# A change to a kernel

A Trainium2 kernel in Tile for eight cores. Each change is traced through the code before it is run; then its result is given, and at the end why.

## The inputs

From the reference program:

~~~python
D_MODEL = 1024
BATCH = 1
SEQ = 1024
DEPTH = 1
DEC_BATCH = 1
DEC_SEQ = 1024
PAST_LEN = 128
HEAD_DIM = 64
A_GROUPS = ((128, 1), (512, 4), (2048, 16))
A_HEADS_PER_GROUP = 4
A_HEADS = A_HEADS_PER_GROUP * len(A_GROUPS)
A_WIDTH = A_HEADS * HEAD_DIM
A_OUT = A_HEADS_PER_GROUP * HEAD_DIM
A_QBLOCK = 64
B_HEADS = 8
B_WIDTH = B_HEADS * HEAD_DIM
GRID_W = 64
NA_ROWS = 8
NA_COLS = 16
NA_QROWS = 8
NA_QCOLS = 16
ROPE_THETA = 500000.0
ROPE_DIMS = HEAD_DIM // 4
D_FF = 4 * D_MODEL
IN_COLS = 3 * A_WIDTH + 3 * B_WIDTH + 2 * D_MODEL
LN_EPS = 1e-5
DEEPNORM_ALPHA = (2.0 * DEPTH) ** 0.25
DEEPNORM_BETA = (8.0 * DEPTH) ** -0.25
NEG_INF = -1e30
kernel_name = "hybrid_dilated_neighbourhood_encoder"
_drawn_inputs = setup_float32
def setup_float32(seed: int = 0) -> dict:
    key = jax.random.key(0)
    ks = jax.random.split(key, 16)
    def nrm(k, shape, scale):
        return jax.random.normal(k, shape, jnp.float32) * scale
    return {
        'x_prompt': nrm(ks[0], (BATCH, SEQ, D_MODEL), 1.0),
        'x_sample': nrm(ks[1], (DEC_BATCH, DEC_SEQ, D_MODEL), 1.0),
        'w_in': nrm(ks[2], (DEPTH, D_MODEL, IN_COLS), D_MODEL ** -0.5),
        'b_gate': nrm(ks[3], (DEPTH, 2, D_MODEL), 0.1),
        'w_branch_a': nrm(ks[4], (DEPTH, A_OUT, D_MODEL), A_OUT ** -0.5),
        'w_branch_b': nrm(ks[5], (DEPTH, B_WIDTH, D_MODEL), B_WIDTH ** -0.5),
        'w_out': nrm(ks[6], (DEPTH, D_MODEL, D_MODEL), DEEPNORM_BETA * D_MODEL ** -0.5),
        'rel_pos_bias': nrm(ks[7], (DEPTH, B_HEADS, 2 * NA_ROWS - 1, 2 * NA_COLS - 1), 0.1),
        'ln1_g': 1.0 + nrm(ks[8], (DEPTH, D_MODEL), 0.02),
        'ln1_b': nrm(ks[9], (DEPTH, D_MODEL), 0.02),
        'w_ff1': nrm(ks[10], (DEPTH, D_MODEL, D_FF), D_MODEL ** -0.5),
        'b_ff1': nrm(ks[11], (DEPTH, D_FF), 0.02),
        'w_ff2': nrm(ks[12], (DEPTH, D_FF, D_MODEL), DEEPNORM_BETA * D_FF ** -0.5),
        'b_ff2': nrm(ks[13], (DEPTH, D_MODEL), 0.02),
        'ln2_g': 1.0 + nrm(ks[14], (DEPTH, D_MODEL), 0.02),
        'ln2_b': nrm(ks[15], (DEPTH, D_MODEL), 0.02),
    }
def setup_float32(seed=0):
    import zlib
    import numpy as np
    out = dict(_drawn_inputs(seed))
    spreads = {}
    factors = {'b_gate': 25.655,
     'rel_pos_bias': 8.0,
     'ln1_g': 7.681,
     'ln1_b': 7.326,
     'b_ff1': 19.572,
     'b_ff2': 120.487,
     'ln2_g': 24.19,
     'ln2_b': 23.892}
    for name, (base, spread) in spreads.items():
        noise = np.random.default_rng([zlib.crc32(name.encode()), seed]).standard_normal(out[name].shape)
        drawn = base * np.exp(spread * noise) if base else spread * noise
        out[name] = jnp.asarray(drawn.astype(out[name].dtype))
    for name, factor in factors.items():
        out[name] = (out[name] * factor).astype(out[name].dtype)
    return out
def setup_inputs():
    return {k: jnp.asarray(v).astype(jnp.bfloat16) for k, v in setup_float32(0).items()}
~~~

## The kernel

This version passes the check below.

~~~python
import numpy as np
import concourse.bass as bass
from concourse import mybir
from concourse.kernels.custom_comms.operand import get_peer_info
from concourse.libnrt import PhysicalAddress, logical_to_physical_core_id
BF = mybir.dt.bfloat16
F32 = mybir.dt.float32
ACT = mybir.ActivationFunctionType
ALU = mybir.AluOpType
NEG = -1e30
ALPHA = 2.0 ** 0.25
EPS = 1e-5
RG = [list(range(8))]
PW = 48
FA = 102
def input_shard_spec():
    return {}
def _np_bf16(a):
    import ml_dtypes
    return np.ascontiguousarray(np.asarray(a, dtype=np.float32).astype(ml_dtypes.bfloat16))
CCOLS = [(0, 23), (8, 31), (24, 31), (40, 24)]
CLO = [8, 0, 0, 0]
def _consts():
    half = 8
    inv = 500000.0 ** (-np.arange(half, dtype=np.float64) / half)
    ang = np.arange(1024, dtype=np.float64)[None, :] * inv[:, None]
    C = np.concatenate([np.cos(ang), np.cos(ang)], 0)
    S = np.concatenate([-np.sin(ang), np.sin(ang)], 0)
    rope = np.concatenate([C, S], 1)
    ident = np.eye(128)
    p = np.arange(128)[:, None]
    kk = np.arange(256)[None, :]
    m0 = np.where(np.abs(kk - 64 - p) <= 64, 0, NEG)
    m1a = np.where(np.abs(kk - p) <= 64, 0, NEG)
    m1b = np.where(np.abs(kk - 128 - p) <= 64, 0, NEG)
    k1 = np.arange(128)[None, :]
    m2 = np.where((k1 % 2) == (p % 2), 0, NEG)
    small = np.concatenate([ident, m0, m1a, m1b, m2, ident[::-1]], 1)
    mb = []
    for Rr in range(2):
        for Cc in range(4):
            r = 8 * Rr + p // 16
            c = 16 * Cc + p % 16
            c0, n = CCOLS[Cc]
            kr = (4 * Rr + np.arange(12))[None, :, None]
            kc = (c0 + np.arange(n))[None, None, :]
            wr = np.clip(r - 4, 0, 8)[:, :, None]
            wc = np.clip(c - 8, 0, 48)[:, :, None]
            ok = (kr >= wr) & (kr < wr + 8) & (kc >= wc) & (kc < wc + 16)
            mb.append(np.where(ok, 0, NEG).reshape(128, -1))
    maskb = np.concatenate(mb, 1)
    return _np_bf16(rope), _np_bf16(small), _np_bf16(maskb)
def kernel(tc, ins, outs):
    nc = tc.nc
    rope_c, small_c, maskb_c = _consts()
    rope_d = nc.inline_tensor(rope_c, name="rope_c")
    small_d = nc.inline_tensor(small_c, name="small_c")
    maskb_d = nc.inline_tensor(maskb_c, name="maskb_c")
    TB = maskb_c.shape[1]
    win = ins["w_in"][0].rearrange("(k p) f -> p k f", p=128)
    stgA = nc.dram_tensor("stgA", [1024, FA], F32)
    stgB = nc.dram_tensor("stgB", [1024, 128], BF)
    vbd = nc.dram_tensor("vbd", [1024, 192], BF)
    rpbd = nc.dram_tensor("rpbd", [2, 24 * PW], BF)
    from contextlib import ExitStack
    es = ExitStack()
    with es:
        P = es.enter_context(tc.tile_pool(name="persist", bufs=1))
        PS = es.enter_context(tc.tile_pool(name="ps", bufs=1, space=bass.MemoryType.PSUM))
        def ps_mm(shape, dt=F32):
            return PS.tile(shape, dt, tag="mm", name="mm", bufs=3)
        def ps_s(shape, dt=F32):
            return PS.tile(shape, dt, tag="s", name="s", bufs=2)
        def ps_t(shape, dt=BF):
            return PS.tile(shape, dt, tag="t", name="t", bufs=3)
        def ps_v(shape, dt=F32):
            return PS.tile(shape, dt, tag="t", name="t", bufs=3)
        small = P.tile([128, 1152], BF, name="small")
        xown = P.tile([128, 2, 1024], BF, name="xown")
        vecs = P.tile([128, 64], F32, name="vecs")
        hb = P.tile([128, 16], F32, name="hb")
        halfc = P.tile([128, 1], F32, name="halfc")
        nc.gpsimd.memset(halfc[:], -0.5)
        x1T = P.tile([128, 8, 256], BF, name="x1T")
        ident = small[:, 0:128]
        m0 = small[:, 128:384]
        m1 = [small[:, 384:640], small[:, 640:896]]
        m2 = small[:, 896:1024]
        J = small[:, 1024:1152]
        M = es.enter_context(tc.tile_pool(name="mid", bufs=1))
        KB = 1024
        wout = M.tile([128, 8, 1024], BF, name="wout", offset=0)
        mergedT = M.tile([128, 8, 256], BF, name="mergedT", offset=16 * KB)
        wbr = M.tile([128, 6, 1024], BF, name="wbr", offset=20 * KB)
        attnT = M.tile([128, 6, 256], BF, name="attnT", offset=32 * KB)
        sg = M.tile([128, 8, 512], BF, name="sg", offset=35 * KB)
        E = ExitStack()
        EP = E.enter_context(tc.tile_pool(name="early", bufs=1))
        WX = E.enter_context(tc.tile_pool(name="wgx", bufs=1))
        E1 = ExitStack()
        EA = E1.enter_context(tc.tile_pool(name="early1", bufs=1, side="right"))
        xT = EA.tile([128, 8, 1024], BF, name="xT")
        wqkv = EA.tile([128, 8, 960], BF, name="wqkv")
        rope = EA.tile([128, 2048], BF, name="rope")
        maskb = EA.tile([128, TB], BF, name="maskb")
        Eb = EA.tile([128, 2, 16 * PW], BF, name="Eb")
        Er = EA.tile([128, 2, 16 * PW], BF, name="Er")
        rp = EA.tile([2, 24, PW], BF, name="rp")
        vBn = EA.tile([128, 8, 192], BF, name="vBn")
        xoT = EP.tile([128, 8, 256], BF, name="xoT")
        Tb = EP.tile([128, 2, TB], BF, name="Tb")
        vecr = EP.tile([64, 128], BF, name="vecr")
        q01 = EP.tile([128, 1024], BF, name="q01")
        kz = [EP.tile([128, 1024], BF, tag=f"u{g}", name=f"kz{g}", bufs=1) for g in range(2)]
        q2 = EP.tile([128, 1024], BF, name="q2")
        k2 = EP.tile([128, 1024], BF, name="k2")
        qB = EP.tile([128, 1024], BF, name="qB")
        kBz = [EP.tile([128, 1024], BF, name=f"kBz{h}") for h in range(2)]
        nc.gpsimd.memset(kz[0][64:128, :], 0.0)
        nc.gpsimd.memset(kz[1][0:64, :], 0.0)
        nc.gpsimd.memset(q2[64:128, :], 0.0)
        nc.gpsimd.memset(k2[64:128, :], 0.0)
        nc.gpsimd.memset(kBz[0][64:128, :], 0.0)
        nc.gpsimd.memset(kBz[1][0:64, :], 0.0)
        vg0 = EP.tile([128, 9, 64], BF, name="vg0")
        vg1 = EP.tile([128, 8, 64], BF, name="vg1")
        vg2 = EP.tile([128, 8, 64], BF, name="vg2")
        vB = [EP.tile([128, 128], BF, name=f"vB{i}") for i in range(16)]
        oA = [EP.tile([128, 8, 34], F32, name=f"oA{g}") for g in range(3)]
        oB = EP.tile([128, 8, 128], BF, name="oB")
        got = {}
        def et(shape, dt, tag, bufs=2):
            return EP.tile(shape, dt, tag=tag, name=tag, bufs=bufs)
        es.enter_context(tc.manual_schedule(engines={mybir.EngineType.SP, mybir.EngineType.PE, mybir.EngineType.DVE, mybir.EngineType.Activation}))
        warm = EP.tile([128, 512], BF, name="warm")
        nc.vector.memset(warm[:], 0.0)
        pws = [ps_s([128, 512]) for _ in range(2)]
        for n in range(13):
            nc.tensor.matmul(pws[n > 6][:], warm[:, 0:128], warm[:], start=True, stop=True)
        woken = EP.tile([128, 1], F32, name="woken")
        nc.vector.memset(rp[:], 0.0)
        nc.vector.memset(rope[:, 0:1024], 1.0)
        nc.vector.memset(rope[:, 1024:2048], 0.0)
        pid = nc.partition_id()
        j = pid % 4
        nc.gpsimd.dma_start(rp[:, 4:19, 8:39], ins["rel_pos_bias"][0, bass.ds(j * 2, 2), :, :])
        nc.gpsimd.dma_start(rpbd[:, :], rp[:].rearrange("h a b -> h (a b)"))
        def ldx(*bounds):
            with tc.If(pid < 4) as br:
                for lo, hi in zip(bounds, bounds[1:]):
                    nc.sync.dma_start_transpose(out=xT[:, :, lo:hi], in_=ins["x_prompt"][0, lo:hi, :])
            with br.Else():
                for lo, hi in zip(bounds, bounds[1:]):
                    nc.sync.dma_start_transpose(out=xT[:, :, lo:hi], in_=ins["x_sample"][0, lo:hi, :])
        def ldq(a, off, n, step, w, eng=nc.sync):
            for i in range(n):
                eng.dma_start(wqkv[:, :, a + i * w:a + (i + 1) * w], win[:, :, bass.ds(j * w + off + i * step, w)])
        if True:
            ldq(0, 0, 2, 256, 64)
            nc.scalar.copy(woken[:], pws[0][:, 0:1])
            ldq(128, 768, 2, 256, 64, nc.scalar)
            ldx(0, 256)
            ldx(256, 384, 512)
            ldq(256, 512, 2, 768, 64)
            for p0 in (0, 64):
                nc.sync.dma_start(rope[p0:p0 + 16, :], rope_d[:, :])
            ldq(768, 2048, 1, 256, 64)
            ldq(832, 3328, 1, 512, 128)
            ldx(512, 768, 1024)
            ldq(640, 1536, 1, 256, 64)
            nc.sync.dma_start(small[:], small_d[:, :])
            ldq(704, 1792, 1, 256, 64)
            ldq(384, 2304, 2, 512, 128)
            for s, nm in enumerate(("x_prompt", "x_sample")):
                nc.sync.dma_start_transpose(out=xoT[:, :, s * 128:(s + 1) * 128], in_=ins[nm][0, bass.ds(pid * 128, 128), :])
            nc.sync.dma_start(xown[:, 0, :], ins["x_prompt"][0, bass.ds(pid * 128, 128), :])
            nc.sync.dma_start(xown[:, 1, :], ins["x_sample"][0, bass.ds(pid * 128, 128), :])
            nc.sync.dma_start(vecr[0:16, :], ins["b_gate"][0].rearrange("g (k p) -> (g k) p", p=128))
            nc.sync.dma_start(vecr[16:24, :], ins["ln1_g"][0].rearrange("(k p) -> k p", p=128))
            nc.sync.dma_start(vecr[24:32, :], ins["ln1_b"][0].rearrange("(k p) -> k p", p=128))
            nc.sync.dma_start(vecr[32:64, :], ins["b_ff1"][0].rearrange("(k p) -> k p", p=128))
            nc.sync.dma_start(maskb[:], maskb_d[:, :])
            for h in range(2):
                src = bass.AP(rpbd, h * 24 * PW, [[PW, 8], [1, 16], [1, 16 * PW]])
                nc.sync.dma_start(Er[:, h, :], src)
            wg = [WX.tile([128, 2048], BF, name=f"wg{k}", offset=k * 4 * KB) for k in range(8)]
            def ldg(*ks):
                for k in ks:
                    nc.sync.dma_start(wg[k][:], win[:, k, 3840:5888])
            ldg(0)
        def proj1(hf, jobs, parts=((0, 512),)):
            pss = [ps_mm([128, 512]) for _ in jobs]
            for c, (lo, w) in enumerate(parts):
                for ps, (a, evac) in zip(pss, jobs):
                    for k in range(8):
                        nc.tensor.matmul(ps[:, lo:lo + w], wqkv[:, k, a:a + 128], xT[:, k, hf * 512 + lo:hf * 512 + lo + w],
                                         start=(k == 0), stop=(k == 7))
                        if k == 4:
                            flush()
                    if c == len(parts) - 1:
                        evac(ps, hf)
        pend = []
        filling = []
        exchanged = []
        def flush():
            while pend:
                pend.pop(0)[1]()
        SWAP = list(range(8, 16)) + list(range(8)) + list(range(16, 32))
        def rope_evac(dsts):
            def f(ps, hf):
                sl = slice(hf * 512, (hf + 1) * 512)
                raw = EA.tile([128, 512], BF, tag="raw", name="raw", bufs=2)
                nc.scalar.copy(raw[:], ps[:])
                rot = EA.tile([128, 512], BF, tag="t2", name="t2", bufs=1)
                t1 = EA.tile([128, 512], BF, tag="t1", name="t1", bufs=2)
                def both():
                    nc.vector.tensor_mul(rot[:], rot[:], rope[:, 1024 + hf * 512:1024 + (hf + 1) * 512])
                def put(p0, n, dst, d0):
                    nc.vector.tensor_add(dst[d0:d0 + n, sl], t1[p0:p0 + n, :], rot[p0:p0 + n, :])
                e1 = nc.vector if filling else nc.gpsimd
                work = [lambda: nc.vector.stream_shuffle(rot[:], raw[:], SWAP),
                        lambda: e1.tensor_mul(t1[:], raw[:], rope[:, hf * 512:(hf + 1) * 512]), both]
                work += [lambda d=d: put(*d) for d in dsts]
                for i, w in enumerate(work):
                    pend.append([-2 * i, w])
            return f
        def kB_evac(ps, hf):
            hs = slice(hf * 512, (hf + 1) * 512)
            nc.scalar.copy(kBz[0][0:64, hs], ps[0:64, :])
            nc.scalar.copy(kBz[1][64:128, hs], ps[64:128, :])
        ev01 = [(0, rope_evac([(0, 128, q01, 0)])), (128, rope_evac([(0, 64, kz[0], 0), (64, 64, kz[1], 64)])),
                (256, rope_evac([(0, 64, q2, 0), (64, 64, k2, 0)]))]
        def vB_part(groups):
            for t2 in groups:
                psv = ps_mm([128, 2, 192])
                for t in range(2):
                    for k in range(8):
                        nc.tensor.matmul(psv[:, t, :], xT[:, k, (t2 * 2 + t) * 128:(t2 * 2 + t + 1) * 128],
                                         wqkv[:, k, 768:960], start=(k == 0), stop=(k == 7))
                        if k % 4 == 3:
                            yield 400
                (nc.vector.tensor_copy if filling else nc.scalar.copy)(vBn[:, t2 * 2:t2 * 2 + 2, :], psv[:])
        proj1(0, ev01[0:2], ((0, 256), (256, 128), (384, 128)))
        proj1(0, ev01[2:3])
        for n, _ in enumerate(vB_part((0, 1))):
            if n == 2:
                flush()
        proj1(1, ev01[0:1], ((0, 256), (256, 256)))
        proj1(1, ev01[1:2])
        def vchunk(ps_ap, lhs, a, n):
            for k in range(8):
                nc.tensor.matmul(ps_ap, lhs(k), wqkv[:, k, a:a + n], start=(k == 0), stop=(k == 7))
        psv = ps_mm([128, 8, 64])
        for i in range(1, 8):
            o = 64 + 128 * (i - 1)
            vchunk(psv[:, i, :], lambda k: xT[:, k, o:o + 128], 640, 64)
            if i == 4:
                flush()
        nc.scalar.copy(vg0[:, 1:8, :], psv[:, 1:8, :])
        psv = ps_mm([64, 2, 64])
        for i, o in ((0, 0), (1, 960)):
            vchunk(psv[:, i, :], lambda k: xT[:, k, o:o + 64], 640, 64)
        nc.scalar.copy(vg0[0:64, 0:9:8, :], psv[:])
        filling.append(True)
        def f_v(dst, view, a):
            psv = ps_mm([128, 8, 64])
            for i in range(8):
                for k in range(8):
                    nc.tensor.matmul(psv[:, i, :], view(i, k), wqkv[:, k, a:a + 64], start=(k == 0), stop=(k == 7))
                    if k % 4 == 3:
                        yield 140
            nc.vector.tensor_copy(dst[:], psv[:])
        def f_proj(a, evac, side=None, hfs=(0, 1)):
            for hf in hfs:
                ps = ps_mm([128, 512])
                for k in range(8):
                    nc.tensor.matmul(ps[:], wqkv[:, k, a:a + 128], xT[:, k, hf * 512:(hf + 1) * 512],
                                     start=(k == 0), stop=(k == 7))
                    yield 263
                    if side is not None and k % 4 == 3:
                        next(side, None)
                        yield 200
                evac(ps, hf)
        def q_evac(ps, hf):
            for Cc in range(4):
                nc.scalar.copy(qB[:, (hf * 4 + Cc) * 128:(hf * 4 + Cc + 1) * 128].rearrange("p (r c) -> p r c", c=16),
                               ps[:].rearrange("p (r c) -> p r c", c=64)[:, :, 16 * Cc:16 * Cc + 16])
        def f_vB():
            yield from vB_part((2, 3))
            nc.sync.dma_start(vbd[:, :].rearrange("(t p) f -> p t f", p=128), vBn[:])
            ldg(1, 2)
            nc.sync.dma_start(vg2[:], vbd[:, 0:64].rearrange("(m r) f -> m r f", r=8))
            ldg(3, 4)
            for half in range(4):
                for Cc in range(4):
                    c0, n = CCOLS[Cc]
                    eng = nc.sync if Cc % 2 else nc.gpsimd
                    eng.dma_start(vB[half * 4 + Cc][0:4 * n, :],
                                      vbd[:, :].rearrange("(r c) f -> r c f", c=64)[4 * half:4 * half + 4, c0:c0 + n, 64:192])
            ldg(5, 6, 7)
            nc.sync.dma_start(wbr[:, 0:2, :], ins["w_branch_a"][0].rearrange("(k p) f -> p k f", p=128))
            nc.sync.dma_start(wbr[:, 2:6, :], ins["w_branch_b"][0].rearrange("(k p) f -> p k f", p=128))
        offs = {}
        off = 0
        for Rr in range(2):
            for Cc in range(4):
                offs[(Rr, Cc)] = off
                off += 12 * CCOLS[Cc][1]
        def f_bias():
            for h in range(2):
                for q in range(2):
                    ps = ps_mm([128, 8 * PW])
                    nc.tensor.matmul(ps[:], J, Er[:, h, q * 8 * PW:(q + 1) * 8 * PW], start=True, stop=True)
                    nc.scalar.mul(Eb[:, h, q * 8 * PW:(q + 1) * 8 * PW], ps[:], 8.0)
                    yield
            for Rr in range(2):
                for Cc in range(4):
                    c0, n = CCOLS[Cc]
                    off = offs[(Rr, Cc)]
                    for h in range(2):
                        ev = Eb[:, h, :].rearrange("p (a b) -> p a b", b=PW)
                        ev = ev[:, 4 - 4 * Rr:16 - 4 * Rr, CLO[Cc]:CLO[Cc] + n]
                        nc.gpsimd.tensor_add(Tb[:, h, off:off + 12 * n].rearrange("p (a b) -> p a b", b=n), ev,
                                             maskb[:, off:off + 12 * n].rearrange("p (a b) -> p a b", b=n))
        tg = [EP.tile([128, 8, 64], BF, name=f"tg{g}") for g in range(3)]
        def combine():
            rA = got["A"]
            st = rA[:].bitcast(BF).rearrange("p r (g f) -> p r g f", f=68)
            stf = rA[:].rearrange("p r (g f) -> p r g f", f=34)
            cf = EP.tile([128, 8, 3], F32, name="cf")
            mm_ = EP.tile([128, 8], F32, name="mmx")
            nc.vector.tensor_copy(cf[:], stf[:, :, :, 32])
            nc.vector.tensor_reduce(mm_[:], cf[:], mybir.AxisListType.X, ALU.min)
            nc.vector.tensor_sub(cf[:], mm_[:].unsqueeze(2).to_broadcast([128, 8, 3]), cf[:])
            nc.scalar.activation(cf[:], cf[:], ACT.Exp)
            dn = EP.tile([128, 8, 3], F32, name="dn")
            nc.vector.tensor_mul(dn[:], cf[:], stf[:, :, :, 33])
            ds_ = EP.tile([128, 8], F32, name="ds_")
            nc.vector.tensor_reduce(ds_[:], dn[:], mybir.AxisListType.X, ALU.add)
            nc.vector.reciprocal(ds_[:], ds_[:])
            nc.vector.tensor_mul(cf[:], cf[:], ds_[:].unsqueeze(2).to_broadcast([128, 8, 3]))
            for g in range(3):
                nc.vector.tensor_mul(tg[g][:], st[:, :, g, 0:64], cf[:, :, g].unsqueeze(2).to_broadcast([128, 8, 64]))
            nc.vector.tensor_add(tg[0][:], tg[0][:], tg[1][:])
            nc.vector.tensor_add(tg[0][:], tg[0][:], tg[2][:])
        def transposes_A():
            for s in range(2):
                pt = ps_s([128, 2, 128], BF)
                for k in range(2):
                    nc.tensor.transpose(pt[:, k, :], tg[0][:, 4 * s + 2 * k:4 * s + 2 * k + 2, :].rearrange("p a b -> p (a b)"), ident)
                nc.scalar.copy(attnT[:, 0:2, s * 128:(s + 1) * 128], pt[:])
        def transposes_B():
            rB = got["B"]
            for s in range(2):
                pt = ps_t([128, 4, 128], BF)
                for k in range(4):
                    got["trB"] = nc.tensor.transpose(pt[:, k, :], rB[:, 4 * s + k, :], ident).ins.name
                nc.vector.tensor_copy(attnT[:, 2:6, s * 128:(s + 1) * 128], pt[:])
        def f_xo():
            pvv = ps_t([128, 64], BF)
            nc.tensor.transpose(pvv[:], vecr[:], ident[0:64, 0:64])
            nc.vector.tensor_copy(vecs[:], pvv[:])
            nc.vector.tensor_scalar(hb[:], vecs[:, 0:16], 0.5, None, ALU.mult)
            yield 70
        def f_gates():
            for f in range(8):
                if f == 7:
                    transposes_A()
                ps = ps_mm([128, 512])
                th = et([128, 512], BF, "thm", 2)
                for g in range(2):
                    if f == 7 and g == 1:
                        assert exchanged
                        transposes_B()
                    for k in range(8):
                        nc.tensor.matmul(ps[:, g * 256:(g + 1) * 256], wg[k][:, g * 1024 + f * 128:g * 1024 + (f + 1) * 128],
                                         xoT[:, k, :], start=(k == 0), stop=(k == 7))
                        if k % 2 == 1:
                            yield 270
                def tanh(f=f, ps=ps, th=th):
                    for g in range(2):
                        nc.scalar.activation(th[:, g * 256:(g + 1) * 256], ps[:, g * 256:(g + 1) * 256], ACT.Tanh,
                                             bias=hb[:, g * 8 + f:g * 8 + f + 1], scale=0.5)
                pend.append([1, tanh])
                pend.append([-8, lambda f=f, th=th: nc.vector.tensor_scalar(sg[:, f, :], th[:], 0.5, 0.5, ALU.mult, ALU.add)])
                if f == 4:
                    combine()
        bias = f_bias()
        fillers = [
            ("vB", f_vB()),
            ("vg1", f_v(vg1, lambda i, k: xT[:, k, :].rearrange("p (s r) -> p r s", r=4)[:, i // 2, 128 * (i % 2):128 * (i % 2) + 128], 704)),
            ("qk2", f_proj(256, ev01[2][1], None, (1,))),
            ("xo", f_xo()),
            ("qB", f_proj(384, q_evac, bias)),
            ("kB", f_proj(512, kB_evac, bias)),
            ("gates", f_gates()),
        ]
        done = set()
        seen = set()
        credit = [0.0]
        def step():
            name, gen = fillers[0]
            try:
                c = next(gen)
                for p in pend:
                    p[0] += 1
                for p in [p for p in pend if p[0] > 3]:
                    pend.remove(p)
                    p[1]()
                return c
            except StopIteration:
                done.add(name)
                fillers.pop(0)
                return 0
        def fill(ns):
            credit[0] += ns
            while fillers and credit[0] > 0:
                credit[0] -= step()
        def require(*names):
            if all(n in seen for n in names):
                return
            seen.update(names)
            while not all(n in done for n in names):
                step()
            flush()
        def block(q, k, mask, nk, chunks, fin, den, alt=False):
            c = {}
            def s1():
                ps = ps_s([128, nk])
                nc.tensor.matmul(ps[:], q(), k(), start=True, stop=True)
                st = ps
                negm = et([128, 1], F32, "negm", 4)[:, 0:1] if den is None else den[0]
                nc.vector.tensor_tensor_reduce(out=st[:, 0:nk], in0=ps[:], in1=mask, scale=-0.125, scalar=3e38,
                                               op0=ALU.add, op1=ALU.min, accum_out=negm)
                pb = et([128, 384], BF, "pb", 3)
                d = et([128, 1], F32, "den", 4)[:, 0:1] if den is None else den[1]
                nc.scalar.activation(pb[:, 0:nk], st[:, 0:nk], ACT.Exp, scale=-1.0, bias=negm, accum_out=d)
                c["pb"], c["d"] = pb, d
            def s2():
                pb = c["pb"]
                pt = ps_t([128, 3, 128], BF)
                ptb = et([128, 3, 128], BF, "ptb", 3)
                cpy = nc.scalar.copy if alt else nc.vector.tensor_copy
                o = 0
                for ci, (n, v) in enumerate(chunks):
                    nc.tensor.transpose(pt[0:n, ci, :], pb[:, o:o + n], ident)
                    o += n
                if all(ch[0] == chunks[0][0] for ch in chunks):
                    n = chunks[0][0]
                    cpy(ptb[0:n, 0:len(chunks), :], pt[0:n, 0:len(chunks), :])
                else:
                    for ci, (n, v) in enumerate(chunks):
                        cpy(ptb[0:n, ci, :], pt[0:n, ci, :])
                c["ptb"] = ptb
            def s3():
                pv = ps_v([128, 64])
                for ci, (n, v) in enumerate(chunks):
                    nc.tensor.matmul(pv[:], c["ptb"][0:n, ci, :], v, start=(ci == 0), stop=(ci == len(chunks) - 1))
                fin(pv, c["d"])
            return s1, s2, s3
        def finA(g, i):
            def f(pv, d):
                nc.scalar.copy(oA[g][:, i, 0:32].bitcast(BF), pv[:])
                if i == 7:
                    if g == 0:
                        nc.gpsimd.dma_start(stAv[0].rearrange("(b p) f -> p b f", p=128), oA[0][:])
                    elif g == 1:
                        for h in range(2):
                            nc.sync.dma_start(stAv[1][512 * h:512 * h + 512, :].rearrange("(p r) f -> p r f", r=4),
                                                oA[1][:].rearrange("p (r h) f -> p h r f", h=2)[:, h])
                    else:
                        nc.sync.dma_start(stAv[2].rearrange("(p i) f -> p i f", i=8), oA[2][:])
                        exchange_A()
            return f
        def exchange_A():
            rA = got["A"] = EP.tile([128, 8, FA], F32, tag="u0", name="rA", bufs=1)
            with tc.collective(replica_groups=RG, shared_outs=[rA[:]], sems=1) as cc:
                (recv,) = cc.sems
                inc = cc.remote_dma_broadcast_einops(rA[:], stgA[:, :], remote_sem=recv, rearrange="R (S p) f -> S p R f")
                cc.wait_inc(recv, inc, acquire=[rA[:]])
        def stA(g, i):
            return (oA[g][:, i, 32:33], oA[g][:, i, 33:34])
        def finB(i, h):
            def f(pv, d):
                rc = et([128, 1], F32, "rc", 4)
                nc.vector.reciprocal(rc[:], d)
                if h == 0:
                    nc.scalar.mul(oB[:, i, 0:64], pv[:], rc[:, 0:1])
                else:
                    nc.vector.tensor_scalar(oB[:, i, 64:128], pv[:], rc[:, 0:1], None, ALU.mult)
                if h == 1:
                    Rr, Cc = i // 4, i % 4
                    dst = stgB[:, :].rearrange("(r c) f -> r c f", c=64)[8 * Rr:8 * Rr + 8, 16 * Cc:16 * Cc + 16, :]
                    nc.sync.dma_start(dst, oB[:, i, :])
            return f
        stAv = [stgA[:, g * 34:(g + 1) * 34] for g in range(3)]
        q1v = q01[:].rearrange("p (s r) -> p r s", r=4)
        k1v = kz[1][:].rearrange("p (s r) -> p r s", r=4)
        q2v = q2[:].rearrange("p (m r) -> p r m", r=8)
        k2v = k2[:].rearrange("p (m r) -> p r m", r=8)
        qBv = qB[:].rearrange("p (b q) -> p b q", q=128)
        kBv = [kBz[h][:].rearrange("p (r c) -> p r c", c=64) for h in range(2)]
        jobs = []
        for i in range(8):
            lo, hi = max(0, 128 * i - 64), min(1024, 128 * i + 192)
            ch = [(64 if c in (0, 8) else 128, vg0[0:64 if c in (0, 8) else 128, c, :]) for c in (i, i + 1)]
            mo = lo - (128 * i - 64)
            jobs.append(((), block(lambda i=i: q01[:, 128 * i:128 * i + 128], lambda lo=lo, hi=hi: kz[0][:, lo:hi],
                                   m0[:, mo:mo + hi - lo], hi - lo, ch, finA(0, i), stA(0, i)), 670))
        for i in range(8):
            r, h = i // 2, i % 2
            jobs.append((("vg1",) if i < 7 else ("vg1", "qk2"), block(lambda r=r, h=h: q1v[:, r, 128 * h:128 * h + 128], lambda r=r: k1v[:, r, :], m1[h], 256,
                                         [(128, vg1[:, 2 * r, :]), (128, vg1[:, 2 * r + 1, :])], finA(1, i), stA(1, i)), 670))
        for i in range(8):
            jobs.append((("vB", "qk2"), block(lambda i=i: q2v[:, i, :], lambda i=i: k2v[:, i, :], m2, 128,
                                               [(128, vg2[:, i, :])], finA(2, i), stA(2, i)), 670))
        for Rr in range(2):
            for Cc in range(4):
                c0, n = CCOLS[Cc]
                i = Rr * 4 + Cc
                for h in range(2):
                    o = offs[(Rr, Cc)]
                    ch = [(4 * n, vB[(Rr + a) * 4 + Cc][0:4 * n, 64 * h:64 * h + 64]) for a in range(3)]
                    jobs.append((("vB", "qB", "kB", "xo"),
                                 block(lambda h=h, i=i: qBv[:, i, :],
                                       lambda h=h, Rr=Rr, c0=c0, n=n: kBv[h][:, 4 * Rr:4 * Rr + 12, c0:c0 + n],
                                       Tb[:, h, o:o + 12 * n], 12 * n, ch, finB(i, h), None, alt=False), 430))
        def ldf(k, h, eng):
            return eng.dma_start(wff1[k][:, h * 2048:(h + 1) * 2048], ins["w_ff1"][0, k * 128:(k + 1) * 128, h * 2048:(h + 1) * 2048])
        e1_open = True
        N = len(jobs)
        for i in range(N + 3):
            w = jobs[min(i, N - 1)][2]
            if i < N:
                require(*jobs[i][0])
                if i >= 24 and e1_open:
                    e1_open = False
                    for _ in range(4):
                        step()
                    E1.close()
                    F1C = ExitStack()
                    F1 = F1C.enter_context(tc.tile_pool(name="ff1", bufs=1, side="right", reuse_waits="tile"))
                    wff1 = [F1.tile([128, 4096], BF, name=f"wff1_{k}") for k in range(8)]
                if i in (31, 34):
                    h = slice(0, 4) if i == 31 else slice(4, 8)
                    nc.scalar.dma_start(wout[:, h, :], ins["w_out"][0].rearrange("(k p) f -> p k f", p=128)[:, h, :])
                jobs[i][1][0]()
            fill(w / 2)
            if 0 <= i - 2 < N:
                jobs[i - 2][1][1]()
            fill(w / 2)
            if 0 <= i - 3 < N:
                jobs[i - 3][1][2]()
        rB = got["B"] = EP.tile([128, 8, 128], BF, tag="u1", name="rB", bufs=1)
        with tc.collective(replica_groups=RG, shared_outs=[rB[:]], sems=1) as cc:
            (recv,) = cc.sems
            inc = cc.remote_dma_broadcast_einops(rB[:], stgB[:, :], remote_sem=recv, rearrange="R (S p) f -> S p R f")
            cc.wait_inc(recv, inc, acquire=[rB[:]])
        exchanged.append(True)
        require("gates")
        flush()
        for h in range(2):
            for k in range(8):
                d = ldf(k, h, nc.sync)
                if h == 0 and k == 0:
                    tc.add_manual_dep(d.ins, got["trB"], mybir.DependencyInfo(mybir.DependencyClass.Sync, mybir.DependencyReason.DATA),
                                      reason="the exchange goes first")
        tms = [P.tile([128, 256], BF, name=f"tm{i}") for i in range(2)]
        tms += [M.tile([128, 256], BF, name=f"tm{2 + i}", offset=43 * KB + 512 * i) for i in range(2)]
        def branch(s, f):
            ps = (ps_mm if f % 2 else ps_s)([128, 256])
            fs = slice(f * 128, (f + 1) * 128)
            ts = slice(s * 128, (s + 1) * 128)
            for k in range(2):
                nc.tensor.matmul(ps[:, 0:128], wbr[:, k, fs], attnT[:, k, ts], start=(k == 0), stop=(k == 1))
            for k in range(2, 6):
                nc.tensor.matmul(ps[:, 128:256], wbr[:, k, fs], attnT[:, k, ts], start=(k == 2), stop=(k == 5))
            tm = tms[(8 * s + f) % 4]
            nc.vector.tensor_mul(tm[:].rearrange("p (g t) -> p g t", g=2), ps[:].rearrange("p (g t) -> p g t", g=2),
                                 sg[:, f, :].rearrange("p (g s t) -> p s g t", g=2, s=2)[:, s])
            nc.gpsimd.tensor_add(mergedT[:, f, ts], tm[:, 0:128], tm[:, 128:256])
        for f in range(8):
            branch(0, f)
        for f in range(4):
            branch(1, f)
        E.close()
        L = es.enter_context(tc.tile_pool(name="late", bufs=1, reuse_waits="tile"))
        wff2 = [L.tile([128, 4, 1024], BF, name=f"wff2_{k}") for k in range(8)]
        gb = L.tile([128, 5, 1024], BF, name="gb")
        z = [L.tile([128, 1024], F32, name=f"z{s}") for s in range(2)]
        xh = [L.tile([128, 1024], BF, name=f"xh{s}") for s in range(2)]
        def lt(shape, dt, tag, bufs=2):
            return L.tile(shape, dt, tag=tag, name=tag, bufs=bufs)
        for q in range(8):
            nc.sync.dma_start(wff2[q][:], ins["w_ff2"][0, q * 512:(q + 1) * 512, :].rearrange("(k p) f -> p k f", p=128))
        for i, nm in enumerate(["ln1_g", "ln1_b", "b_ff2", "ln2_g", "ln2_b"]):
            nc.sync.dma_start(gb[:, i, :], ins[nm][0:1, :].to_broadcast([128, 1024]))
        def ln_stats(stt):
            mv = lt([128, 2], F32, "mv")
            nc.vector.bn_aggr(mv[:], stt[:].rearrange("p a b -> p (a b)"))
            rs = lt([128, 1], F32, "rs")
            nc.vector.tensor_scalar(rs[:], mv[:, 1:2], EPS, None, ALU.add)
            nc.gpsimd.tensor_tensor(rs[:], rs[:], halfc[:], ALU.pow)
            return mv, rs
        stts = [lt([128, 3, 6], F32, f"stt{s}", 1) for s in range(2)]
        lnv = {}
        def wo(s, h, mid=None):
            for i, c0, n in ([(0, 0, 512)], [(1, 512, 256), (2, 768, 256)])[h]:
                ps = ps_mm([128, n])
                hs = slice(c0, c0 + n)
                for k in range(8):
                    nc.tensor.matmul(ps[:], mergedT[:, k, s * 128:(s + 1) * 128], wout[:, k, hs], start=(k == 0), stop=(k == 7))
                if i == 1 and mid is not None:
                    mid()
                nc.vector.scalar_tensor_tensor(z[s][:, hs], xown[:, s, hs], ALPHA, ps[:], ALU.mult, ALU.add)
                nc.vector.bn_stats(stts[s][:, i, :], z[s][:, hs])
            if h == 1:
                lnv[s] = ln_stats(stts[s])
        def norm(s):
            mv, rs = lnv[s]
            if s == 1:
                nc.vector.tensor_scalar(xh[s][:], z[s][:], mv[:, 0:1], rs[:, 0:1], ALU.subtract, ALU.mult)
                return
            nm = lt([128, 1], F32, "nm")
            nc.vector.scalar_tensor_tensor(nm[:], mv[:, 0:1], -1.0, rs[:], ALU.mult, ALU.mult)
            nc.vector.tensor_scalar(xh[s][:, 0:512], z[s][:, 0:512], mv[:, 0:1], rs[:, 0:1], ALU.subtract, ALU.mult)
            nc.scalar.activation(xh[s][:, 512:1024], z[s][:, 512:1024], ACT.Identity, bias=nm[:, 0:1], scale=rs[:, 0:1])
        def x1t(s):
            onA = (2, 5, 7) if s == 0 else (3, 6)
            lst = [[k for k in range(8) if k not in onA], list(onA)]
            pts = [ps_t([128, len(q), 128], BF) for q in lst]
            loc = {k: pts[i][:, q.index(k), :] for i, q in enumerate(lst) for k in q}
            for k in range(8):
                nc.tensor.transpose(loc[k], xh[s][:, k * 128:(k + 1) * 128], ident)
            for k in range(8):
                if k in onA:
                    nc.scalar.activation(x1T[:, k, s * 128:(s + 1) * 128], loc[k], ACT.Identity, bias=vecs[:, 24 + k:25 + k], scale=vecs[:, 16 + k:17 + k])
                else:
                    nc.vector.tensor_scalar(x1T[:, k, s * 128:(s + 1) * 128], loc[k], vecs[:, 16 + k:17 + k], vecs[:, 24 + k:25 + k], ALU.mult, ALU.add)
        def ff1(f, t0, n):
            ps = ps_mm([128, n])
            for k in range(8):
                nc.tensor.matmul(ps[:], wff1[k][:, f * 128:(f + 1) * 128], x1T[:, k, t0:t0 + n], start=(k == 0), stop=(k == 7))
            rl = lt([128, 256], BF, "rl", 3)
            nc.scalar.activation(rl[:, 0:n], ps[:], ACT.Relu, bias=vecs[:, 32 + f:33 + f])
            (nc.gpsimd if n == 128 and t0 == 0 else nc.vector).tensor_mul(hidT[:, f, t0:t0 + n], rl[:, 0:n], rl[:, 0:n])
        wo(0, 0)
        for f in range(4, 8):
            branch(1, f)
        wo(0, 1)
        norm(0)
        wo(1, 0)
        wo(1, 1, lambda: x1t(0))
        hidT = M.tile([128, 32, 256], BF, name="hidT", offset=20 * KB)
        xr = [M.tile([128, 1024], F32, name=f"xr{s}", offset=(36 + 4 * s) * KB) for s in range(2)]
        NF = 12
        norm(1)
        for f in range(NF):
            if f == NF - 4:
                x1t(1)
            ff1(f, 0, 128)
        for f in range(NF):
            ff1(f, 128, 128)
        for f in range(NF, 32):
            ff1(f, 0, 256)
        nc.vector.scalar_tensor_tensor(gb[:, 1, :], gb[:, 1, :], ALPHA, gb[:, 2, :], ALU.mult, ALU.add)
        nc.gpsimd.tensor_mul(xr[0][:], xh[0][:], gb[:, 0, :])
        nc.vector.scalar_tensor_tensor(xr[0][:], xr[0][:], ALPHA, gb[:, 1, :], ALU.mult, ALU.add)
        F1C.close()
        GP = es.enter_context(tc.tile_pool(name="gat", bufs=1, side="right", reuse_waits="tile"))
        gat = [GP.tile([128, 8, 1024], BF, name=f"gat{s}") for s in range(2)]
        gbs = {1: gb, 2: M.tile([128, 5, 512], BF, name="gbh", offset=0), 4: M.tile([128, 5, 256], BF, name="gbq", offset=5 * KB)}
        xq = M.tile([128, 1024], BF, name="xq", offset=8 * KB)
        stq = [M.tile([128, 6, 6], F32, name=f"stq{i}", offset=10 * KB + 512 * i) for i in range(2)]
        stc = [M.tile([128, 2, 6], F32, name=f"stc{i}", offset=11 * KB + 128 * i) for i in range(2)]
        stx = [M.tile([128, 2, 4, 6], F32, name=f"stx{i}", offset=12 * KB + 512 * i) for i in range(2)]
        blk = M.tile([128, 4, 6], F32, name="blk", offset=13 * KB)
        G = M.tile([128, 128], F32, name="G", offset=14 * KB)
        epsc = M.tile([128, 1], F32, name="epsc", offset=13 * KB + 512)
        nc.gpsimd.memset(epsc[:], EPS)
        nc.gpsimd.memset(blk[:], 0.0)
        for q in range(4):
            nc.gpsimd.memset(blk[32 * q:32 * q + 32, q, :], 1.0)
        nc.gpsimd.tensor_add(G[:, 0:64], ident[:, 0:64], ident[:, 64:128])
        nc.gpsimd.tensor_add(G[:, 96:128], G[:, 0:32], G[:, 32:64])
        for q in range(3):
            nc.gpsimd.tensor_copy(G[:, 32 * q:32 * q + 32], G[:, 96:128])
        xrd = M.tile([128, 256], BF, name="xrd", offset=15 * KB + 512)
        GROUPS = [(0, 32, 4, 0), (32, 32, 4, 256), (64, 64, 2, 512)]
        for nq in (2, 4):
            T, W = 128 // nq, 1024 // nq
            for q in range(nq):
                nc.vector.tensor_copy(gbs[nq][T * q:T * q + T, :, :], gb[T * q:T * q + T, :, W * q:W * q + W])
        for t0, T, nq, o in GROUPS:
            W = 1024 // nq
            for q in range(nq):
                nc.sync.dma_start(xq[T * q:T * q + T, o:o + W], xh[1][t0:t0 + T, W * q:W * q + W])
        for t0, T, nq, o in GROUPS:
            cs = slice(o, o + 1024 // nq)
            nc.gpsimd.tensor_mul(xr[1][:, cs], xq[:, cs], gbs[nq][:, 0, :])
            nc.vector.scalar_tensor_tensor(xrd[:] if t0 == 32 else xr[1][:, cs], xr[1][:, cs], ALPHA, gbs[nq][:, 1, :], ALU.mult, ALU.add)
        with tc.collective(replica_groups=RG, shared_outs=[gat[0][:], gat[1][:]], sems=5) as cc:
            def send(i, pieces, acq):
                recv = cc.sems[i]
                for arm in tc.SwitchCoreId([mybir.EngineType.Pool], n=128):
                    rank = arm.logical % 8
                    base = arm.logical - rank
                    phys = [PhysicalAddress.from_phys(logical_to_physical_core_id(base + r, 0)) for r in range(8)]
                    peer = [get_peer_info(phys[r], phys[0]) for r in range(8)]
                    if rank == 0:
                        if i == 0:
                            cc.wait_entry_barrier(synchronizes=[])
                        cc.wait_inc(recv, sum(bin(peer[r].peer_dma_mask).count("1") for r in range(1, 8)), acquire=[acq])
                    else:
                        me = peer[rank]
                        cc.remote_dma_fused([bass.RemoteDMATransfer(dma_engine_mask=me.peer_dma_mask, pieces=[
                            ([bass.Src(src)], [bass.Dst(dst[:, rank, :], rid=me.peer_routing_id, pnc=me.peer_pid, write_sem=recv.sem)])
                            for src, dst in pieces])])
            def stats2(mv):
                sd = lt([128, 1], F32, "sd")
                nc.scalar.activation(sd[:], mv[:, 1:2], ACT.Sqrt, bias=epsc[:, 0:1])
                return sd
            def out_ln(s, mv, zs, cols, gq, src=None):
                sd = stats2(mv)
                rs = lt([128, 1], F32, "rs")
                for j, (a, n) in enumerate(cols):
                    hs = slice(zs + a, zs + a + n)
                    nc.vector.scalar_tensor_tensor(z[s][:, hs], z[s][:, hs] if src is None else src, mv[:, 0:1], gq[:, 3, a:a + n], ALU.subtract, ALU.mult)
                    if j == 0:
                        nc.vector.reciprocal(rs[:], sd[:])
                    nc.vector.scalar_tensor_tensor(xh[s][:, hs], z[s][:, hs], rs[:, 0:1], gq[:, 4, a:a + n], ALU.mult, ALU.add)
            for c0, n in ((0, 512), (512, 384), (896, 128)):
                ps = ps_mm([128, n])
                for f in range(32):
                    nc.tensor.matmul(ps[:], hidT[:, f, 0:128], wff2[f // 4][:, f % 4, c0:c0 + n], start=(f == 0), stop=(f == 31))
                nc.vector.tensor_add(z[0][:, c0:c0 + n], ps[:], xr[0][:, c0:c0 + n])
                w = 256 if c0 == 0 else 128
                for q in range(n // w):
                    nc.vector.bn_stats(stq[0][:, (q if c0 == 0 else c0 // 128 - 2 + q), :], z[0][:, c0 + q * w:c0 + (q + 1) * w])
            mv = lt([128, 2], F32, "mv")
            nc.vector.bn_aggr(mv[:], stq[0][:].rearrange("p a b -> p (a b)"))
            out_ln(0, mv, 0, [(0, 512), (512, 512)], gb)
            for h in range(2):
                hs = slice(512 * h, 512 * h + 512)
                send(h, [(xh[0][:, hs], gat[0][:, :, hs])], gat[0][:, :, hs])
                nc.scalar.dma_start(outs[0][0, 0:128, hs], xh[0][:, hs], cond=pid < 1)
                nc.sync.dma_start(outs[0][0, 128:1024, hs].rearrange("(r p) f -> p r f", p=128), gat[0][:, 1:8, hs], cond=pid < 1)
            def ff2(t0, T, nq, o, c0, n, mid=None, at=20):
                W = 1024 // nq
                ps = ps_mm([128, n])
                if t0 == 32:
                    for q in range(nq):
                        nc.tensor.matmul(ps[T * q:T * q + T, :], ident[:, T * q:T * q + T], xrd[:], start=True, stop=False)
                for f in range(32):
                    if f == at and mid is not None:
                        mid()
                    for q in range(nq):
                        nc.tensor.matmul(ps[T * q:T * q + T, :], hidT[:, f, 128 + t0:128 + t0 + T],
                                         wff2[f // 4][:, f % 4, W * q + c0:W * q + c0 + n], start=(f == 0 and t0 != 32), stop=(f == 31))
                if t0 == 32:
                    return ps[:]
                zs = slice(o + c0, o + c0 + n)
                nc.vector.tensor_add(z[1][:, zs], ps[:], xr[1][:, zs])
                return z[1][:, zs]
            def finish(t0, T, nq, o, mv, src=None):
                W = 1024 // nq
                out_ln(1, mv, o, [(0, W)], gbs[nq], src)
                send({0: 2, 64: 3, 32: 4}[t0], [(xh[1][T * q:T * q + T, o:o + W], gat[1][t0:t0 + T, :, W * q:W * q + W]) for q in range(nq)], gat[1][t0:t0 + T, :, :])
                for q in range(nq):
                    eng = nc.sync if q % 2 == 0 else nc.scalar
                    eng.dma_start(outs[1][0, t0:t0 + T, W * q:W * q + W], xh[1][T * q:T * q + T, o:o + W], cond=pid < 1)
                nc.sync.dma_start(outs[1][0, 128:1024, :].rearrange("(r p) f -> p r f", p=128)[t0:t0 + T], gat[1][t0:t0 + T, 1:8, :], cond=pid < 1)
            def share(j, i, pst):
                nc.tensor.matmul(pst[:, 24 * i:24 * i + 24], G[:], stx[j][:, i, :, :].rearrange("p a b -> p (a b)"), start=True, stop=True)
            def quarter(j, mid=None):
                zz = ff2(*GROUPS[j], 0, 256, mid)
                nc.vector.bn_stats(stc[j][:, 0, :], zz)
                nc.vector.tensor_mul(stx[j][:, 0, :, :], blk[:], stc[j][:, 0:1, :].to_broadcast([128, 4, 6]))
                return zz
            def close(j, src):
                pst = ps_v([128, 24])
                share(j, 0, pst)
                mv = lt([128, 2], F32, "mv")
                nc.vector.bn_aggr(mv[:], pst[:])
                finish(*GROUPS[j], mv, src)
            quarter(0)
            st = stq[1]
            for i, (c0, n) in enumerate(((0, 384), (384, 128))):
                zz = ff2(*GROUPS[2], c0, n, (lambda: close(0, None)) if i == 0 else None)
                nc.vector.bn_stats(st[:, i, :], zz)
                for h in range(2):
                    nc.vector.tensor_copy(st[64 * h:64 * h + 64, 2 + i, :], st[64 - 64 * h:128 - 64 * h, i, :])
            mv = lt([128, 2], F32, "mv")
            nc.vector.bn_aggr(mv[:], st[:, 0:4, :].rearrange("p a b -> p (a b)"))
            finish(*GROUPS[2], mv)
            close(1, quarter(1))
~~~

## The check

Each version is built for the chip and then run in the instruction-level simulator with its race detector on. The run must end, and the outputs must be finite and agree with the reference within bounds. A version can fail by a data race, a semaphore race, a deadlock, NaN or inf, wrong values, a read of memory that it has not written, or a refusal by the build. The simulator fills memory that was never written with NaN and refuses most reads of bytes that still belong to an earlier tile. Tile gives a tile its slot at its first write; tiles of one tag take their slots in the order in which the code first writes them, while other ready work may be reordered; a deadlock over slots is found when the kernel is built.

## Change 1, to the kernel above

~~~diff
--- before.py
+++ after.py
@@ -162,10 +162,10 @@
             ldx(0, 256)
             ldx(256, 384, 512)
             ldq(256, 512, 2, 768, 64)
+            ldq(768, 2048, 1, 256, 64)
+            ldq(832, 3328, 1, 512, 128)
             for p0 in (0, 64):
                 nc.sync.dma_start(rope[p0:p0 + 16, :], rope_d[:, :])
-            ldq(768, 2048, 1, 256, 64)
-            ldq(832, 3328, 1, 512, 128)
             ldx(512, 768, 1024)
             ldq(640, 1536, 1, 256, 64)
             nc.sync.dma_start(small[:], small_d[:, :])
@@ -425,6 +425,7 @@
             flush()
         def block(q, k, mask, nk, chunks, fin, den, alt=False):
             c = {}
+            byd = den is not None and all(n == 128 for n, _ in chunks)
             def s1():
                 ps = ps_s([128, nk])
                 nc.tensor.matmul(ps[:], q(), k(), start=True, stop=True)
@@ -432,12 +433,16 @@
                 negm = et([128, 1], F32, "negm", 4)[:, 0:1] if den is None else den[0]
                 nc.vector.tensor_tensor_reduce(out=st[:, 0:nk], in0=ps[:], in1=mask, scale=-0.125, scalar=3e38,
                                                op0=ALU.add, op1=ALU.min, accum_out=negm)
-                pb = et([128, 384], BF, "pb", 3)
+                pb = EA.tile([128, 256], BF, tag="pbA", name="pbA", bufs=5) if byd else et([128, 384], BF, "pb", 3)
                 d = et([128, 1], F32, "den", 4)[:, 0:1] if den is None else den[1]
                 nc.scalar.activation(pb[:, 0:nk], st[:, 0:nk], ACT.Exp, scale=-1.0, bias=negm, accum_out=d)
                 c["pb"], c["d"] = pb, d
             def s2():
                 pb = c["pb"]
+                if byd:
+                    c["ptb"] = EA.tile([128, 2, 128], BF, tag="ptbA", name="ptbA", bufs=7)
+                    nc.sync.dma_start_transpose(out=c["ptb"][:, 0:len(chunks), :], in_=pb[:, 0:nk])
+                    return
                 pt = ps_t([128, 3, 128], BF)
                 ptb = et([128, 3, 128], BF, "ptb", 3)
                 cpy = nc.scalar.copy if alt else nc.vector.tensor_copy
@@ -457,7 +462,7 @@
                 for ci, (n, v) in enumerate(chunks):
                     nc.tensor.matmul(pv[:], c["ptb"][0:n, ci, :], v, start=(ci == 0), stop=(ci == len(chunks) - 1))
                 fin(pv, c["d"])
-            return s1, s2, s3
+            return s1, s2, s3, byd
         def finA(g, i):
             def f(pv, d):
                 nc.scalar.copy(oA[g][:, i, 0:32].bitcast(BF), pv[:])
@@ -529,11 +534,14 @@
             return eng.dma_start(wff1[k][:, h * 2048:(h + 1) * 2048], ins["w_ff1"][0, k * 128:(k + 1) * 128, h * 2048:(h + 1) * 2048])
         e1_open = True
         N = len(jobs)
+        late = {}
+        for i, jb in enumerate(jobs):
+            late.setdefault(i + (6 if jb[1][3] else 3), []).append(jb[1][2])
         for i in range(N + 3):
             w = jobs[min(i, N - 1)][2]
             if i < N:
                 require(*jobs[i][0])
-                if i >= 24 and e1_open:
+                if i >= 30 and e1_open:
                     e1_open = False
                     for _ in range(4):
                         step()
@@ -545,12 +553,14 @@
                     h = slice(0, 4) if i == 31 else slice(4, 8)
                     nc.scalar.dma_start(wout[:, h, :], ins["w_out"][0].rearrange("(k p) f -> p k f", p=128)[:, h, :])
                 jobs[i][1][0]()
+                if jobs[i][1][3]:
+                    jobs[i][1][1]()
             fill(w / 2)
-            if 0 <= i - 2 < N:
+            if 0 <= i - 2 < N and not jobs[i - 2][1][3]:
                 jobs[i - 2][1][1]()
             fill(w / 2)
-            if 0 <= i - 3 < N:
-                jobs[i - 3][1][2]()
+            for s3 in late.get(i, ()):
+                s3()
         rB = got["B"] = EP.tile([128, 8, 128], BF, tag="u1", name="rB", bufs=1)
         with tc.collective(replica_groups=RG, shared_outs=[rB[:]], sems=1) as cc:
             (recv,) = cc.sems
~~~

### Trace

1. Hunks in order.
 - H1 moves `ldq(768, 2048, ...)` and `ldq(832, 3328, ...)` ahead of the two `rope` loads. All are on the sync queue, into `wqkv` and `rope`.
 - H2 adds the flag `byd`: `den` is given and every chunk is 128 long.
 - H3 gives byd jobs `pb` from EA, tag `pbA`, 5 slots of [128, 256] BF. It gives `ptb` from EA, tag `ptbA`, 7 slots of [128, 2, 128] BF, filled by a sync transposing DMA. PE transposes, the `pt` PSUM tile and the copy go away for those jobs.
 - H4 returns `byd` as a fourth element.
 - H5 builds `late`: s3 runs at trip i+6 for byd jobs and i+3 for the others.
 - H6 closes E1 at trip 30 instead of 24.
 - H7 issues s2 of byd jobs directly after s1, skips it at i-2, and runs s3 from `late`.

2. H1. Do the moved loads overlap the rope writes? They write `wqkv` columns 768:832 and 832:960, while rope writes `rope[p0:p0 + 16, :]`; the tiles are disjoint. The first reader of those columns is `vB_part`, traced later, and rope's first reader is in `pend`, also traced later. Program order between each write and its read is unchanged, so this closes.

3. H2, which jobs are byd? Group 0 has `(64 if c in (0, 8) else 128 ...) for c in (i, i + 1)`. Job 0 has lengths 64, 128 and is not byd. Jobs 1 to 6 have 128, 128 and are byd. Job 7 has c = 7, 8, lengths 128, 64, and is not byd. Groups 1 (jobs 8-15, two chunks) and 2 (jobs 16-23, one chunk) are byd throughout. Group B passes `None` as `den`, so jobs 24-39 are not.

4. H3, layout. The passing use `out=xT[:, :, lo:hi]` with a [rows, 1024] source gives out[p, k, r] = in[r, 128k+p]. The new call, with source [128, nk] and `len(chunks)` blocks, gives out[p, c, r] = pb[r, 128c+p]. That is what PE transposes of columns `o:o + n` gave. For nk = 256 there are two blocks, for nk = 128 one. Legality: the Trainium skill's DMA page asks for issue from SP or ACT, a 2-byte dtype, partitions in multiples of 16, an SBUF destination and 32-byte alignment. BF, 128 partitions and 512-byte slots meet this. The same page warns of two transposing streams in flight; every printed transposing DMA is on `nc.sync`, so there is one stream.

5. H3, slots. `pbA` is written by the activation in s1 and read by the DMA in s2 of the same trip; its five slots recycle on that read. `ptbA`: job i writes at trip i, and its s3 reads at the end of trip i+6. At trip i+6 the live jobs are i to i+6, which is 7 tiles for 7 slots. Job i+7 writes at trip i+7, after job i's s3. Job 8 at trip 8 comes after only six earlier byd writes (jobs 1-6), so it takes the seventh slot. Job 9 reuses job 1's slot, and job 1's s3 ran at trip 7. No slot cycle arises here.

6. Space. EA grows by 5*512 + 7*512 = 6144 bytes. EA before: xT 16384, wqkv 15360, rope 4096, maskb 5232, Eb and Er 6144, rp 2304, vBn 3072, raw/t1/t2 5120, in all 57712. It is now 63856 bytes. The pool that replaces it on the same side, `ff1`, holds 8*8192 = 65536 bytes while EP and WX are still open. That is more than the new EA, with the left side the same apart from small tiles, and it fits in the passing kernel. The growth closes.

7. H6. Does anything use EA after trip 30? The last byd s3 is job 23 at trip 29, before the close at the top of trip 30. `vB`, `qk2`, `qB`, `kB` are required by trip 24, so `xT`, `wqkv`, `Eb` and `maskb` have no later traced reader. `wff1` is first written after the job loop, in `ldf`. This closes.

8. `exchange_A()` runs when job 23's s3 does, now at trip 29 rather than 26. Could `combine()` reach `got["A"]` earlier? It runs after f = 4 of `f_gates`, 40 yields of 270 = 10800 ns. Filler work before gates is 3200+2240+2104+70+5008+5008 = 17630 ns, against 24*670 = 16080 ns of credit by trip 24. `require` finishes the rest. Trips 24 to 29 add at most 6*430 = 2580 ns, about one value of f. So `got["A"]` is set first.

9. H5 and H7, s3 order. `late[3]` = [job 0]; `late[7]` = [1]; `late[8]` = [2]; `late[9]` = [3]; `late[10]` = [4, 7], because job 4 is 4+6 and job 7 is 7+3. `late[11]` = [5] and `late[12]` = [6]. Groups 1 and 2 run in order at 14 to 29. B jobs run at 27 to 42, and `range(N + 3)` ends at 42, so none is lost. Group 0 alone is reordered: job 7 finishes before jobs 5 and 6.

10. Does anything depend on job 7 being last? `finA` tests `if i == 7:` and for g = 0 issues `nc.gpsimd.dma_start(stAv[0].rearrange("(b p) f -> p b f", p=128), oA[0][:])`. It is traced at trip 10 and reads all eight blocks of `oA[0]`. Writers of `oA[0][:, i, 0:32]` are only `nc.scalar.copy(oA[g][:, i, 0:32].bitcast(BF), pv[:])` in each job's `finA`. For i = 5 and 6 those come at trips 11 and 12. Columns 32 and 33 of those blocks were written in s1, but columns 0:32 were not.

11. Could dependency tracking repair it? The DMA is traced before the two copies, so the copies are later writers and are made to wait for the DMA's read. The read cannot wait for them. `oA[0]` has its own tag and no memset, and EP has no earlier tile at its address, so those bytes are never written before the read: two blocks of 32 fp32 per partition.

12. Consequence downstream. The NaN fill goes to `stgA` rows 640:896, columns 0:32, then by the broadcast into `rA`. In `combine` it meets `tensor_mul(tg[g][:], st[:, :, g, 0:64], ...)`, so NaN would reach attnT and the outputs if the read itself did not stop the run. The stores of groups 1 and 2 fire at trips 21 and 29, after all their jobs, and are sound.

13. Forecast. Layout, slots, space, E1's close and the collective's place hold. The certain fault, on every schedule, is the group 0 store at trip 10, which reads columns 0:32 of blocks 5 and 6 of `oA[0]` before any write. Its first event is a read of never-written memory; NaN in `combine` is the later form of the same fault.

Verdict before the run: it reads memory that it has not written, or goes out of bounds (chance of passing: 3 in 100).

### Result

The version read memory that it had not written, or went out of bounds.

~~~text
concourse.bass_interp.WorkerFailure: Worker process crashed during simulation: 1 (exit code 1), 2 (exit code 1), 3 (exit code 1), 4 (exit code 1), 5 (exit code 1), 6 (exit code 1), 7 (exit code 1), 8 (exit code 1)
Worker 1 raised RuntimeError: Attempt to read data for sbuf tensor oA0_168 (id: 55) accessed memory that's partially uninitialized
(The other workers' errors are in this exception's `raised`, and on stderr.)
~~~

## Trying a fix

Step 10 found this fault: the message's `oA0_168` is the tile `oA[0]`, partially uninitialized because blocks 5 and 6 lack columns 0:32 when job 7 issues the store. The repair must issue each group's store at its eighth completion, whatever the order; counting in `finA` covers all three groups.

~~~diff
--- before.py
+++ after.py
@@ -467,5 +467,6 @@
             def f(pv, d):
                 nc.scalar.copy(oA[g][:, i, 0:32].bitcast(BF), pv[:])
-                if i == 7:
+                got[g] = got.get(g, 0) + 1
+                if got[g] == 8:
                     if g == 0:
                         nc.gpsimd.dma_start(stAv[0].rearrange("(b p) f -> p b f", p=128), oA[0][:])
~~~

Group 0 now reaches eight at trip 12, after job 6's copy, so its store follows all eight writes. Groups 1 and 2 still reach eight at trips 21 and 29, and the integer keys do not meet "A", "B" or "trB" in `got`. No tile or slot count changes. The remaining risk is a fault hidden behind the early stop, in the later transposing DMAs, the close at trip 30 or the exchange beside them; the recount finds none. Chance of passing: 87 in 100.

The patched version passed the check.

The pass confirms that storing at the eighth completion cures the fault, and that the transposing DMAs, slots and close at trip 30 hold with it in the simulator; the patched version was not run on a chip. The whole change is kept; group 0's store is issued at trip 12 instead of 10. The repair did not have to count in every group: groups 1 and 2 keep their order, job 15 and job 23 still finish last, and `i == 7` was already right for them. Only group 0's condition had to change. No other place needs mending.

## Why change 1 failed

The deciding rule, that a read of unwritten memory fails, comes from the check and the message. A write traced after a read can only be ordered behind it, so the tracking of dependencies cannot supply the missing data.

Before the change every s3 came three trips after its s1, so job 7 was the last of its group and `if i == 7:` meant that the tile was complete. By the code, a chip would also ship rows 640 to 895 of `stgA` without their attention values; this was not run.

The trace in hindsight. Steps 9 and 10 decided it, and both hold: the list `late[10]` = [4, 7] puts job 7 before jobs 5 and 6. Recounting the trips, the 6144-byte growth, the 63856-byte total, the 17630 ns of filler and rows 640:896 gives the same numbers. On step 11's "EP has no earlier tile at its address", the message settles that bytes of the tile were uninitialized. The patched version's pass, in the simulator, settles the doubts on the transposing DMA, the slots, the space and the close at trip 30.

To carry over. When a change gives different delays to members of one group, list the new completion order and check each action keyed to a fixed last index, here `if i == 7:`, against the member that now finishes last.
